# A change to a kernel

A Trainium2 kernel in Tile. Each change is traced through the code before it is run; then its result is given, and at the end why.

## The inputs

From the reference program:

~~~python
D_MODEL = 1024
BATCH = 1
SEQ = 1024
DEPTH = 1
CHUNK = 64
RET_HEADS = 4
RET_QK_DIM = 256
RET_V_DIM = 256
RET_QK = RET_HEADS * RET_QK_DIM
RET_V = RET_HEADS * RET_V_DIM
POOL_WINDOWS = (2, 4, 8, 16)
POOL_GROUPS = 4
POOL_GROUP_DIM = 256
POOL_WIDTH = POOL_GROUPS * POOL_GROUP_DIM
N_BRANCH = 2
IN_WIDTH = 2 * RET_QK + 2 * RET_V + POOL_WIDTH + N_BRANCH * D_MODEL
D_FF = 2816
ROPE_BASE = 10000.0
NORM_EPS = 1e-6
FFN_RES_WEIGHT = 0.5
kernel_name = "hybrid_retention_pool_macaron"
_drawn_inputs = setup_inputs
def setup_inputs(seed: int = 0) -> dict:
    key = jax.random.key(seed)
    ks = jax.random.split(key, 20)
    f32 = jnp.float32
    def nrm(k, shape, fan_in):
        return jax.random.normal(k, shape, f32) * (fan_in ** -0.5)
    def gain(k, shape):
        return 1.0 + 0.02 * jax.random.normal(k, shape, f32)
    return {
        "x": jax.random.normal(ks[0], (BATCH, SEQ, D_MODEL), f32),
        "norm_ffn1": gain(ks[1], (DEPTH, D_MODEL)),
        "ffn1_w_in": nrm(ks[2], (DEPTH, D_MODEL, 2 * D_FF), D_MODEL),
        "ffn1_w_out": nrm(ks[3], (DEPTH, D_FF, D_MODEL), D_FF),
        "norm_mix": gain(ks[4], (DEPTH, D_MODEL)),
        "w_in": nrm(ks[5], (DEPTH, D_MODEL, IN_WIDTH), D_MODEL),
        "gate_bias": 0.02 * jax.random.normal(ks[6], (DEPTH, N_BRANCH, D_MODEL), f32),
        "pool_w": nrm(ks[7], (DEPTH, POOL_GROUPS, POOL_GROUP_DIM, POOL_GROUP_DIM), POOL_GROUP_DIM),
        "pool_scale": gain(ks[8], (DEPTH, POOL_WIDTH)),
        "w_ret_up": nrm(ks[9], (DEPTH, RET_V, D_MODEL), RET_V),
        "w_pool_up": nrm(ks[10], (DEPTH, POOL_WIDTH, D_MODEL), POOL_WIDTH),
        "w_out": nrm(ks[11], (DEPTH, D_MODEL, D_MODEL), D_MODEL),
        "norm_ffn2": gain(ks[12], (DEPTH, D_MODEL)),
        "ffn2_w_in": nrm(ks[13], (DEPTH, D_MODEL, 2 * D_FF), D_MODEL),
        "ffn2_w_out": nrm(ks[14], (DEPTH, D_FF, D_MODEL), D_FF),
        "norm_final": gain(ks[15], (D_MODEL,)),
    }
def setup_inputs(seed=0):
    import zlib
    import numpy as np
    out = dict(_drawn_inputs(seed))
    spreads = {}
    factors = {'norm_ffn1': 5.562,
     'norm_mix': 3.919,
     'gate_bias': 8.0,
     'pool_scale': 20.9,
     'norm_ffn2': 21.38,
     'norm_final': 8.187}
    for name, (base, spread) in spreads.items():
        noise = np.random.default_rng([zlib.crc32(name.encode()), seed]).standard_normal(out[name].shape)
        drawn = base * np.exp(spread * noise) if base else spread * noise
        out[name] = __import__('jax').numpy.asarray(drawn.astype(out[name].dtype))
    for name, factor in factors.items():
        out[name] = (out[name] * factor).astype(out[name].dtype)
    return out
~~~

## The kernel

This version passes the check below.

~~~python
from collections import deque
from contextlib import ExitStack, contextmanager
from itertools import chain
import numpy as np
import concourse.bass as bass
from concourse import mybir
from concourse._compat import with_exitstack
F32 = mybir.dt.float32
F32R = mybir.dt.float32r
AF = mybir.ActivationFunctionType
ALU = mybir.AluOpType
ADD, SUB, MUL = ALU.add, ALU.subtract, ALU.mult
P = 128
S = 1024
D = 1024
KT = D // P
H = S // 2
DFF = 2816
FT = DFF // P
FH = FT // 2
NH = 4
HD = 256
CHUNK = 64
EPS = 1e-6
V_FFN1, V_MIX, V_FFN2, V_FINAL, V_SCALE, V_B0, V_B1 = (i * KT for i in range(7))
NV = 7 * KT
C_ID, C_ONE, C_CNT, C_KDEC, C_QDEC = 0, P, 2 * P, 2 * P + 64, 2 * P + 80
NC = 2 * P + 96
N_MV, N_T4, N_RAW, N_WT, N_TL, N_C2 = 28, 9, 4, 5, 3, 10
LOOK = 4
class Flow:
    def __init__(self):
        self.back, self.rate = deque(), 2
    def run(self, steps):
        ahead = deque()
        for step in chain(steps, [None] * LOOK):
            if step is not None:
                step[0]()
            ahead.append(step)
            if len(ahead) > LOOK:
                done = ahead.popleft()
                if done is not None:
                    done[1]()
                    self.some(self.rate)
    def some(self, n):
        while n and self.back:
            self.back.popleft()()
            n -= 1
    def until(self, ready):
        while not ready():
            self.back.popleft()()
    def add(self, *work):
        self.back.extend(work)
@with_exitstack
def block_kernel(ctx: ExitStack, tc, x, x_tok, vecs, f1_in, f1_out, w_in, pool_w, w_ret, w_pool, w_o,
                 f2_in, f2_out, rope, decay, consts, out):
    nc = tc.nc
    mm = nc.tensor.matmul
    tt = nc.vector.tensor_tensor
    stt = nc.vector.scalar_tensor_tensor
    act = nc.scalar.activation
    copy = nc.scalar.copy
    soon = tc.high_priority
    flow = Flow()
    cp = ctx.enter_context(tc.tile_pool(name="cp", bufs=1))
    sb = ctx.enter_context(tc.tile_pool(name="sb", bufs=1))
    ps = ctx.enter_context(tc.tile_pool(name="ps", bufs=8, space=bass.MemoryType.PSUM))
    dr = ctx.enter_context(tc.tile_pool(name="dr", bufs=1, space=bass.MemoryType.DRAM))
    def mv(name):
        return sb.tile([P, 2, H], F32R, tag="mv", bufs=N_MV, name=name)
    def wt(name):
        return sb.tile([P, 2, 4, P], F32R, tag="wt", bufs=N_WT, name=name)
    def raw(name):
        return sb.tile([P, S], F32, tag="raw", bufs=N_RAW, name=name)
    def tl(name):
        return sb.tile([P, S], F32, tag="tl", bufs=N_TL, name=name)
    def t4(name):
        return sb.tile([P, S], F32, tag="t4", bufs=N_T4, name=name)
    def c2(name):
        return sb.tile([P, H], F32, tag="c2", bufs=N_C2, name=name)
    def bank(name):
        return ps.tile([P, H], F32, tag="ps", name=name)
    def load(dst, src):
        nc.sync.dma_start(dst, src)
    def spill(name, n, width=S):
        return [dr.tile([P, width], F32, tag=f"{name}{i}", name=f"{name}{i}") for i in range(n)]
    def half(t, j):
        return t[:, j * H : (j + 1) * H]
    def flat(w, j, n=4):
        return w[:, j, :n].rearrange("p a b -> p (a b)")
    def split(hi, lo, src):
        copy(hi, src)
        tt(lo, src, hi.bitcast(F32), SUB)
    def split_scaled(hi, lo, src, by):
        act(hi, src, AF.Copy, scale=by)
        stt(lo, src, by, hi.bitcast(F32), MUL, SUB)
    def operand(src, name):
        m = mv(name)
        split(m[:, 0], m[:, 1], src)
        return m
    def weights(src, name):
        w = wt(name)
        n = src.shape[-1] // P
        split(flat(w, 0, n), flat(w, 1, n), src)
        return w
    def mm3(dst, w, m, start, stop):
        mm(dst, w[0], m[0], start=start, stop=False, skip_group_check=True)
        mm(dst, w[0], m[1], start=False, stop=False, skip_group_check=True)
        mm(dst, w[1], m[0], start=False, stop=stop, skip_group_check=True)
    def parts(m, at=slice(None)):
        return m[:, 0, at], m[:, 1, at]
    vec = cp.tile([P, NV], F32, name="vec")
    neg = cp.tile([P, NV], F32, name="neg")
    cst = cp.tile([P, NC], F32, name="cst")
    load(vec, vecs)
    warm = cp.tile([P, 1], F32, name="warm")
    nc.vector.memset(warm, 1.0)
    act(warm, warm, AF.Square)
    nc.vector.tensor_scalar(neg, vec, -1.0, None, MUL)
    ident, ones = cst[:, C_ID : C_ID + P], cst[:, C_ONE : C_ONE + P]
    def inverse_root(sums, n, name):
        m = sums.shape[-1]
        def st(k):
            return sb.tile([P, 8], F32, tag="st", bufs=10, name=f"{name}{k}")[:, :m]
        v, r0, r1, t = st("v"), st("r0"), st("r1"), st("t")
        nc.vector.tensor_scalar(v, sums, 1.0 / n, EPS, MUL, ADD)
        act(r0, v, AF.Sqrt)
        nc.vector.reciprocal(r1, r0)
        tt(t, r1, r1, MUL)
        tt(t, t, v, MUL)
        nc.vector.tensor_scalar(t, t, -0.5, 1.5, MUL, ADD)
        r = sb.tile([P, 8], F32, tag="rt", bufs=3, name=f"{name}r")[:, :m]
        tt(r, r1, t, MUL)
        return r
    def token_sums(ssq, tiles, name):
        sums = bank(f"{name}sum")
        for k, j in enumerate(tiles):
            mm(sums[:, k : k + 1], ssq[:, j * P : (j + 1) * P], ones[:, :1], start=k == 0, stop=True,
               skip_group_check=True)
        return sums[:, : len(tiles)]
    def spread(r, name):
        n = r.shape[-1]
        b = bank(f"{name}b")[:, : n * P]
        dg = c2(f"{name}dg")[:, : n * P]
        for j in range(n):
            nc.vector.tensor_scalar(dg[:, j * P : (j + 1) * P], ident, r[:, j : j + 1], None, MUL)
        mm(b, ones, dg, start=True, stop=True)
        return b
    class Norm:
        def __init__(self, name):
            self.name, self.ssq, self.seen = name, None, set()
        def square(self, mt, tokens, src):
            if self.ssq is None:
                self.ssq = t4(f"{self.name}ssq")
            dst = self.ssq[:, tokens]
            if tokens.start not in self.seen:
                act(dst, src, AF.Square)
                self.seen.update(range(tokens.start, tokens.stop, HD))
            else:
                q = c2(f"{self.name}q{mt}_{tokens.start}")[:, : tokens.stop - tokens.start]
                act(q, src, AF.Square)
                tt(dst, dst, q, ADD)
    class Next(Norm):
        def __init__(self, name, gain, keep=None):
            super().__init__(name)
            self.gain, self.keep = gain, keep
            self.M, self.tiles, self.t1s, self.rb = {}, {}, {}, None
        def quarter(self, mt, tokens, tile):
            src = tile[:, tokens]
            self.tiles[mt, tokens.start // H] = src
            if self.keep is not None:
                load(self.keep[mt][:, tokens], src)
            self.square(mt, tokens, src)
        def put(self, n, i, src, by=None):
            m = mv(f"{self.name}{n}{i}")
            if by is None:
                split(m[:, 0], m[:, 1], src)
            else:
                split_scaled(m[:, 0], m[:, 1], src, by)
            self.M[n, i] = m
        def g(self, mt, v=None):
            v = vec if v is None else v
            return v[:, self.gain + mt : self.gain + mt + 1]
        def r11(self, i):
            self.put("R11", i, self.tiles[i, 0], self.g(i))
        def r12(self, i):
            self.put("R12", i, self.tiles[i, 1], self.g(i))
        def r22(self, i):
            R22 = self.tiles[i + 4, 1]
            act(R22, R22, AF.Copy, scale=self.g(i + 4))
        def t2(self, i):
            R11, R12, R22 = self.tiles[i, 0], self.tiles[i, 1], self.tiles[i + 4, 1]
            t1 = self.t1s[i] = c2(f"{self.name}t1{i}")
            tt(t1, R12, R11, SUB)
            stt(R11, t1, self.g(i, neg), R22, MUL, ADD)
            self.put("T2", i, R11)
        def t1(self, i):
            self.put("T1", i, self.t1s.pop(i), self.g(i))
        def t3(self, i):
            R12, R22 = self.tiles[i, 1], self.tiles[i + 4, 1]
            stt(R12, R12, self.g(i, neg), R22, MUL, ADD)
            self.put("T3", i, R12)
        def r21(self, i):
            self.put("R21", i, self.tiles[i + 4, 0], self.g(i + 4))
        def p22(self, i):
            self.put("R22", i, self.tiles[i + 4, 1])
        def t4_(self, i):
            R21, T2 = self.tiles[i + 4, 0], self.tiles[i, 0]
            stt(R21, R21, self.g(i + 4), T2, MUL, SUB)
            self.put("T4", i, R21)
        def work(self, *steps):
            for f in steps:
                for i in range(4):
                    flow.add(lambda f=f, i=i: f(i))
        def stats(self, sums=None):
            def go():
                r = inverse_root(sums if sums is not None else token_sums(self.ssq, range(8), self.name), D, self.name)
                self.r_tok = r
                rb = t4(f"{self.name}rb")
                for q in range(2):
                    copy(half(rb, q), spread(r[:, 4 * q : 4 * q + 4], f"{self.name}{q}"))
                self.rb = rb
            flow.add(go)
        def operand(self, n, i):
            flow.until(lambda: (n, i) in self.M)
            return self.M[n, i]
        def rms(self):
            flow.until(lambda: self.rb is not None)
            return self.rb
    def strassen(nx, wa, wb, name, evac, end):
        t = {}
        def blocks():
            ra, rb = raw(f"{name}ra"), raw(f"{name}rb")
            load(ra, wa)
            load(rb, wb)
            t.update(L11=half(ra, 0), L12=half(ra, 1), L21=half(rb, 0), L22=half(rb, 1))
        def combine(n, a, b, op):
            t[n] = c2(f"{name}{n}")
            tt(t[n], t[a], t[b], op)
        def prep_w(n):
            def go():
                if n == "L11":
                    blocks()
                elif n == "S2":
                    combine("S1", "L21", "L22", ADD)
                    combine("S2", "S1", "L11", SUB)
                elif n == "S3":
                    combine("S3", "L11", "L21", SUB)
                elif n == "S4":
                    combine("S4", "L12", "S2", SUB)
                t["w", n] = weights(t[n], f"{name}w{n}")
            return go
        def prod(dst, w, m, start, stop):
            for i in range(4):
                mm3(t[dst], parts(t["w", w], i), parts(nx.operand(m, i)), start and i == 0, stop and i == 3)
        def u(n):
            t[n] = c2(f"{name}{n}")
            return t[n]
        def b1():
            t["a"] = bank(f"{name}a")
            prod("a", "L11", "R11", True, False)
            with soon():
                copy(u("p1"), t["a"])
        def b6():
            t["b"] = bank(f"{name}b")
            prod("b", "S2", "T2", True, False)
            with soon():
                tt(u("u2"), t["b"], t["p1"], ADD)
        def b5():
            t["c"] = bank(f"{name}c")
            prod("c", "S1", "T1", True, False)
        def b7():
            prod("b", "S3", "T3", False, False)
            with soon():
                tt(u("u3"), t["b"], t["p1"], ADD)
                evac((1, 1), t["c"], t["u3"])
        def b2():
            prod("a", "L12", "R21", False, True)
            with soon():
                evac((0, 0), t["a"], None)
        def b3():
            prod("c", "S4", "R22", False, True)
            with soon():
                evac((0, 1), t["c"], t["u2"])
        def b4():
            prod("b", "L22", "T4", False, True)
            with soon():
                evac((1, 0), t["b"], t["p1"])
            end()
        return [(prep_w("L11"), b1), (prep_w("S2"), b6), (prep_w("S1"), b5), (prep_w("S3"), b7),
                (prep_w("L12"), b2), (prep_w("S4"), b3), (prep_w("L22"), b4)]
    def in_turn(groups, order=range(7), first=2):
        groups = list(groups)
        steps = [g() for g in groups[:first]]
        for n in order:
            for g in steps:
                yield g[n]
        for g in groups[first:]:
            yield from g()
    def plain(M, nk, src, name, evac):
        t = {}
        for q in range(0, nk, 4):
            def prep(q=q):
                if q == 0:
                    t["raw"] = raw(f"{name}raw")
                    load(t["raw"][:, : nk * P], src)
                t[q] = weights(t["raw"][:, q * P : (q + 4) * P], f"{name}w{q}")
            def body(q=q):
                if q == 0:
                    t["dst"] = [bank(f"{name}d{j}") for j in range(2)]
                for i in range(4):
                    w = parts(t[q], i)
                    m = [parts(M(q + i)[j]) for j in range(2)]
                    first, final = q + i == 0, q + i == nk - 1
                    for j in range(2):
                        mm(t["dst"][j], w[0], m[j][0], start=first, stop=False)
                        mm(t["dst"][j], w[0], m[j][1], start=False, stop=False)
                    for j in range(2):
                        mm(t["dst"][j], w[1], m[j][0], start=False, stop=final)
                if q + 4 == nk:
                    evac(t["dst"])
            yield prep, body
    def ffn_in(nx, w, ops, name, start=None):
        R, T, B, T4 = ops
        hid = {}
        def group(g):
            gate_up = []
            def evac(which, in0, in1):
                if not gate_up:
                    new = tl if start and g == 0 else t4
                    gate_up.extend((new(f"{name}g{g}"), new(f"{name}u{g}")))
                tile, j = which
                dst = half(gate_up[tile], j)
                if in1 is not None:
                    tt(dst, in0, in1, ADD)
                elif nx.rb is not None:
                    tt(dst, in0, half(nx.rb, j), MUL)
                    return
                else:
                    copy(dst, in0)
                flow.add(lambda: tt(dst, dst, half(nx.rms(), j), MUL))
            def end():
                gate, up = gate_up
                def swish():
                    act(gate, gate, AF.Silu)
                def times(j):
                    tt(half(up, j), half(gate, j), half(up, j), MUL)
                flow.add(swish, lambda: times(0), lambda: times(1))
                hid[g] = up
                k = g % FH
                if g < FH:
                    return
                lo, hi, e = hid.pop(k), up, {}
                R11, R12, R21, R22 = half(lo, 0), half(lo, 1), half(hi, 0), half(hi, 1)
                def w1():
                    e["n"], e["m"] = t4(f"{name}n{k}"), c2(f"{name}m{k}")
                    tt(half(e["n"], 0), R12, R11, SUB)
                    tt(half(e["n"], 1), R22, R12, SUB)
                    load(B[k], e["n"])
                def w2():
                    tt(R12, R22, half(e["n"], 0), SUB)
                    load(R[k], lo)
                    load(T[k], hi)
                def w3():
                    tt(e["m"], R21, R12, SUB)
                    load(T4[k], e["m"])
                    done.add(k)
                flow.add(w1, w2, w3)
            if start and g == 0:
                return plain_group(nx, start, f"{name}{g}_", evac, end)
            return lambda: strassen(nx, w[g, 0], w[g, 1], f"{name}{g}_", evac, end)
        done = ops_done[name] = set()
        order = [g for k in range(FH) for g in (k, k + FH)]
        if start:
            return chain(group(0), in_turn((group(g) for g in order[1:]), (0, 4, 1, 2, 3, 5, 6)))
        return in_turn(group(g) for g in order)
    def plain_group(nx, blocks, name, evac, end):
        t, w = {}, {}
        def step(o, i, j):
            def prep():
                if j == 0:
                    w[o, i] = weights(blocks[2 * o + i], f"{name}w{o}{i}")
            def body():
                if i == 0:
                    t[o] = bank(f"{name}{o}{j}")
                for k in range(4):
                    mm3(t[o], parts(w[o, i], k), parts(nx.operand(("R11", "R12", "R21", "R22")[2 * i + j], k)),
                        i == 0 and k == 0, i == 1 and k == 3)
                if i == 1:
                    evac((o, j), t[o], None)
                    if (o, j) == (1, 1):
                        end()
            return prep, body
        return [step(o, i, j) for j in range(2) for i in range(2) for o in range(2)]
    ops_done = {}
    def ffn_out(ops, ready, w, res, name, sink, end, final=False):
        R, T, B, T4 = ops
        t, acc = {}, {}
        S1, S2, S3 = {}, {}, {}
        def kept(store, n, k):
            if k % 2 == 0:
                store[k // 2] = sb.tile([P, S], F32, tag="mv", bufs=N_MV, name=f"{name}{n}{k}")
            return half(store[k // 2], k % 2)
        def both(key, k, src):
            if k % 2 == 0:
                t[key] = (tl if key[0] != "L" else raw)(f"{name}{key}{k}")
                n = min(2, FH - k)
                for z in range(n):
                    load(half(t[key], z), src(k + z))
            return half(t[key], k % 2)
        def p1(k):
            flow.until(lambda: k in ready)
            r = tl(f"{name}r{k}")
            load(r, R[k])
            ra = raw(f"{name}ra{k}")
            load(ra, w[k, :, :S])
            if k == 6:
                for mt in range(KT):
                    acc[mt] = t4(f"{name}acc{mt}")
                    load(acc[mt], res[mt])
            t["x"] = half(ra, 0), half(ra, 1), both("L22a", k, lambda z: w[z, :, 2 * H : 3 * H])
            t["r"] = r
            return half(ra, 0), half(r, 0)
        def p6(k):
            L11, L21, L22 = t["x"]
            s1, s2, s3 = kept(S1, "s1", k), kept(S2, "s2", k), kept(S3, "s3", k)
            tt(s1, L21, L22, ADD)
            tt(s2, s1, L11, SUB)
            tt(s3, L11, L21, SUB)
            return s2, half(t["r"], 1)
        def p2(k):
            r = tl(f"{name}q{k}")
            load(half(r, 0), T[k][:, :H])
            load(half(r, 1), B[k][:, H:])
            t["r"] = r
            L12, s2 = both("L12", k, lambda z: w[z, :, 3 * H :]), half(S2[k // 2], k % 2)
            tt(s2, L12, s2, SUB)
            return L12, half(r, 0)
        def p7(k):
            return half(S3[k // 2], k % 2), half(t["r"], 1)
        def p5(k):
            return half(S1[k // 2], k % 2), both("T1", k, lambda z: B[z][:, :H])
        def p3(k):
            return half(S2[k // 2], k % 2), both("R22", k, lambda z: T[z][:, H:])
        def p4(k):
            return both("L22", k, lambda z: w[z, :, 2 * H : 3 * H]), both("T4", k, lambda z: T4[z])
        bk = {}
        def step(n, f, k, where, start, after):
            o = {}
            def prep():
                L, X = f(k)
                o["w"] = weights(L, f"{name}{n}w{k}")
                o["m"] = operand(X, f"{name}{n}m{k}")
            def body():
                if start and k == 0:
                    for i in range(4):
                        bk[where, i] = bank(f"{name}{n}{where}{i}")
                for i in range(4):
                    mm3(bk[where, i], parts(o["w"], i), parts(o["m"]), start and k == 0, k == FH - 1)
                    if k == FH - 1:
                        after(i)
            return prep, body
        def quarter(mt, j):
            return half(acc[mt], j)
        def onto(mt, j, where, i, last=True):
            q = quarter(mt, j)
            with soon():
                stt(q, bk[where, i], 0.5, q, MUL, ADD)
            if last:
                flow.add(lambda: sink(mt, slice(j * H, (j + 1) * H), acc[mt]))
        def after1(i):
            h = c2(f"{name}p1{i}")
            with soon():
                act(h, bk["a", i], AF.Copy, scale=0.5)
                tt(quarter(i, 1), quarter(i, 1), h, ADD)
            def rest():
                for j in (1, 0):
                    tt(quarter(i + 4, j), quarter(i + 4, j), h, ADD)
            flow.add(rest)
        def after6(i):
            onto(i, 1, "b", i, False)
        def after2(i):
            onto(i, 0, "a", i)
        def after7(i):
            onto(i + 4, 1, "b", i, False)
        def after5(i):
            onto(i + 4, 1, "a", i)
        def after3(i):
            onto(i, 1, "a", i)
            if i == 3:
                end(0)
        def after4(i):
            onto(i + 4, 0, "b", i)
            if i == 3:
                end(1)
        for k in range(FH):
            yield step("p1", p1, k, "a", True, after1)
            yield step("p6", p6, k, "b", True, after6)
        for k in range(FH):
            yield step("p2", p2, k, "a", False, after2)
            yield step("p7", p7, k, "b", False, after7)
        for k in range(FH):
            yield step("p5", p5, k, "a", True, after5)
        for k in range(FH):
            yield step("p3", p3, k, "a", False, after3)
        if not final:
            for k in range(FH):
                yield step("p4", p4, k, "b", False, after4)
            return
        L, X = {}, {}
        def part(i, z):
            tokens = slice(z * HD, (z + 1) * HD)
            q = acc[i + 4][:, tokens]
            with soon():
                stt(q, bk["b", i][:, tokens], 0.5, q, MUL, ADD)
            flow.add(lambda: sink(i + 4, tokens, acc[i + 4]))
            if i == 3:
                end(1 + z)
        def near(k):
            def prep():
                l, r = p4(k)
                L[k], X[k] = (operand(v, f"{name}p4{n}{k}") for v, n in ((l, "w"), (r, "m")))
            def body():
                flow.rate = 1
                for i in range(4):
                    mm3(bk["b", i][:, :HD], parts(L[k], slice(i * P, (i + 1) * P)), parts(X[k], slice(0, HD)), False,
                        k == FH - 1)
                    if k == FH - 1:
                        part(i, 0)
            return prep, body
        def far(i):
            def body():
                flow.rate = 6
                for k in range(FH):
                    mm3(bk["b", i][:, HD:], parts(L[k], slice(i * P, (i + 1) * P)), parts(X[k], slice(HD, H)), False,
                        k == FH - 1)
                part(i, 1)
            return (lambda: None), body
        for k in range(FH):
            yield near(k)
        for i in range(4):
            yield far(i)
    first = Next("n1", V_FFN1)
    xt = {mt: t4(f"x{mt}") for mt in range(KT)}
    ra, rb = raw("ra"), raw("rb")
    lead = half(ra, 0), half(ra, 1), half(rb, 0), half(rb, 1)
    def quarters(j, mts):
        for mt in mts:
            first.tiles[mt, j] = half(xt[mt], j)
            load(first.tiles[mt, j], x[mt, :, j * H : (j + 1) * H])
    load(lead[0], f1_in[0, 0, :, :H])
    quarters(0, range(4))
    load(lead[2], f1_in[0, 1, :, :H])
    load(lead[1], f1_in[0, 0, :, H:])
    quarters(0, range(4, 8))
    load(lead[3], f1_in[0, 1, :, H:])
    quarters(1, range(4))
    quarters(1, range(4, 8))
    load(cst, consts)
    first.work(first.r11, first.r21, first.r12, first.r22, first.p22, first.t2, first.t1, first.t3, first.t4_)
    x_sums = sb.tile([P, 8], F32, tag="ss", bufs=2, name="x_sums")
    def x_square(t):
        r = tl(f"xs{t}")
        load(r, x_tok[t])
        act(r, r, AF.Square, accum_out=x_sums[:, t : t + 1])
    for t in range(8):
        flow.add(lambda t=t: x_square(t))
    first.stats(x_sums)
    ops1 = spill("r", FH), spill("t", FH), spill("b", FH), spill("m", FH, H)
    h1, h2 = spill("h1", KT), spill("h2", KT)
    qs, ks, vs, gs, pooled = (spill(n, KT) for n in ("q", "k", "v", "g", "p"))
    gates = spill("gt", 2 * KT)
    pm, ret = spill("pm", KT), spill("ret", KT)
    def ffn1():
        yield from ffn_in(first, f1_in, ops1, "a", lead)
        yield from ffn_out(ops1, ops_done["a"], f1_out, x, "b", mix.quarter, end1)
    mix = Next("n2", V_MIX, h1)
    def end_of(nx):
        def end(part):
            if part == 0:
                nx.work(nx.r11, nx.r22, nx.t2, nx.t1, nx.t3, nx.p22)
            else:
                nx.work(nx.r21, nx.t4_)
                nx.stats()
        return end
    end1 = end_of(mix)
    tab, stored = {}, set()
    def await_stored(*names):
        flow.until(lambda: stored.issuperset(names))
    def rotary_tables():
        for n, z in (("cos", 0), ("sin", 1)):
            raw_t = tl(f"{n}raw")
            load(raw_t, rope[z])
            tab[n] = t4(n)
            tt(tab[n], raw_t, mix.rms(), MUL)
    def project(kind, n):
        at = {"q": 0, "k": KT, "v": 2 * KT, "g": 3 * KT, "p": 4 * KT, "t": 5 * KT}[kind] + 2 * n
        name = f"{kind}{n}"
        pair = []
        scaled = kind in "gpt"
        def evac(which, in0, in1):
            if not pair:
                pair.extend((t4(f"{name}A"), t4(f"{name}B")))
            tile, j = which
            dst = half(pair[tile], j)
            if in1 is None:
                if scaled:
                    tt(dst, in0, half(mix.rms(), j), MUL)
                else:
                    copy(dst, in0)
                return
            tt(dst, in0, in1, ADD)
            if scaled:
                tt(dst, dst, half(mix.rms(), j), MUL)
        def rotate(j):
            t = {}
            def a():
                if not tab:
                    rotary_tables()
                t["b"], t["c"] = c2(f"{name}b{j}"), c2(f"{name}c{j}")
                t["A"], t["B"] = (half(z, j) for z in pair)
                t["cos"], t["sin"] = half(tab["cos"], j), half(tab["sin"], j)
                tt(t["b"], t["B"], t["sin"], MUL)
                tt(t["c"], t["A"], t["sin"], MUL)
            def b():
                tt(t["A"], t["A"], t["cos"], MUL)
                tt(t["A"], t["A"], t["b"], SUB)
            def c():
                tt(t["B"], t["B"], t["cos"], MUL)
                tt(t["B"], t["B"], t["c"], ADD)
            return a, b, c
        def keep(dst):
            for i, z in enumerate(pair):
                load(dst[2 * n + i], z)
            stored.add(name)
        def swish(i):
            act(pair[i], pair[i], AF.Silu)
            load(gs[2 * n + i], pair[i])
            if i:
                stored.add(name)
        def gate(i):
            z, mt = pair[i], 2 * n + i
            act(z, z, AF.Sigmoid, bias=vec[:, V_B0 + mt : V_B0 + mt + 1])
            load(gates[mt], z)
            if i:
                stored.add(name)
        def window(i):
            win = 2 << n
            t = {}
            def double(step):
                s = t.get("s", pair[i])
                o = t["s"] = t4(f"{name}s{i}_{step}")
                tt(o[:, step:], s[:, step:], s[:, : S - step], ADD)
                copy(o[:, :step], s[:, :step])
            def mean():
                z, s = pair[i], t["s"]
                edge = sb.tile([P, 16], F32, tag="edge", bufs=2, name=f"{name}e{i}")
                tt(edge, s[:, :16], cst[:, C_CNT + 16 * n : C_CNT + 16 * n + 16], MUL)
                tt(edge, edge, z[:, :16], SUB)
                stt(s, s, 1.0 / win, z, MUL, SUB)
                copy(s[:, :16], edge)
                load(pooled[2 * n + i], s)
                if i:
                    stored.add(name)
            return *(lambda b=b: double(1 << b) for b in range(n + 1)), mean
        def end():
            if kind in "qk":
                flow.add(*rotate(0), *rotate(1), lambda: keep(qs if kind == "q" else ks))
                if (kind, n) == heavy[-1]:
                    flow.add(units[0].loads)
            elif kind == "v":
                flow.add(lambda: keep(vs))
            elif kind == "p":
                flow.add(*window(0), *window(1))
            else:
                f = swish if kind == "g" else gate
                flow.add(lambda: f(0), lambda: f(1))
        return lambda: strassen(mix, w_in[at], w_in[at + 1], name, evac, end)
    heavy = [(kind, n) for n in range(4) for kind in "pqk"]
    light = [(kind, n) for kind, m in (("v", 2), ("t", 8), ("g", 4)) for n in range(m)] + [("v", 2), ("v", 3)]
    order = light[:2] + [o for two in zip(heavy, light[2:14]) for o in two] + light[14:]
    def projections():
        for n, step in enumerate(in_turn(project(*o) for o in order)):
            if n == 28:
                flow.rate = 1
            yield step
        flow.rate = 2
    M = {}
    def pool(n):
        Mg, w = {}, []
        def prep():
            await_stored(f"p{n}")
            for i in range(2):
                r = raw(f"pl{n}{i}")
                load(r, pooled[2 * n + i])
                Mg[i] = [operand(half(r, j), f"pl{n}{i}{j}") for j in range(2)]
            r = raw(f"pw{n}")
            load(half(r, 0), pool_w[n])
            w.append(weights(half(r, 0), f"pw{n}"))
        def body():
            for i in range(2):
                mt = 2 * n + i
                dst = [bank(f"px{mt}{j}") for j in range(2)]
                for kt in range(2):
                    for j in range(2):
                        mm3(dst[j], parts(w[0], 2 * kt + i), parts(Mg[kt][j]), kt == 0, kt == 1)
                M[mt] = []
                for j in range(2):
                    m = mv(f"po{mt}{j}")
                    split_scaled(m[:, 0], m[:, 1], dst[j], vec[:, V_SCALE + mt : V_SCALE + mt + 1])
                    M[mt].append(m)
        return prep, body
    def pool_up():
        for mt in range(KT):
            def evac(dst, mt=mt):
                gt = raw(f"pg{mt}")
                await_stored(f"t{(KT + mt) // 2}")
                load(gt, gates[KT + mt])
                for j in range(2):
                    tt(half(gt, j), dst[j], half(gt, j), MUL)
                load(pm[mt], gt)
            yield from plain(M.get, KT, w_pool[mt], f"pu{mt}", evac)
    def fillers():
        for n in range(4):
            yield pool(n)
        yield from pool_up()
    def by_token(get, scale, name):
        slots = []
        for jj in range(2):
            b = bank(f"{name}b{jj}")
            m = mv(f"{name}{jj}")
            for z in range(2):
                for i in range(2):
                    j = 2 * jj + z
                    nc.tensor.transpose(b[:, z * HD + i * P : z * HD + (i + 1) * P], get(i)[:, j * P : (j + 1) * P],
                                        ident)
            for z in range(2):
                sl = slice(z * HD, (z + 1) * HD)
                split_scaled(m[:, 0, sl], m[:, 1, sl], b[:, sl], scale(2 * jj + z))
            slots.append(m)
        return slots
    def col(t, n):
        return t[:, n : n + 1]
    class Unit:
        def __init__(self, h, nh):
            self.h, self.nh, self.name = h, nh, f"{h}{nh}"
        def loads(self):
            await_stored(*(f"{n}{self.h}" for n in "qkv"))
            at = slice(self.nh * H, (self.nh + 1) * H)
            self.src = {}
            for n, spilled in (("v", vs), ("q", qs), ("k", ks)):
                r = self.src[n] = tl(f"{n}{self.name}")
                for i in range(2):
                    load(half(r, i), spilled[2 * self.h + i][:, at])
            if self.nh == 0:
                self.dec = sb.tile([P, H], F32, tag="dec", bufs=1, name=f"dec{self.h}")
                load(self.dec, decay[self.h])
                self.ss = sb.tile([P, 8], F32, tag="ss", bufs=2, name=f"ss{self.h}")
                self.O = {}
        def follow(self, u):
            self.dec, self.ss, self.O, self.state = u.dec, u.ss, u.O, u.state
        def values(self):
            self.V = by_token(lambda i: half(self.src["v"], i), lambda j: col(mix.r_tok, 4 * self.nh + j),
                              f"v{self.name}")
        def keys(self):
            self.kd = by_token(lambda i: half(self.src["k"], i), lambda j: col(cst, C_KDEC + 4 * self.h + j),
                               f"kd{self.h}")
        def operands(self):
            self.Q = [operand(half(self.src["q"], i), f"q{self.name}{i}") for i in range(2)]
            self.K = [operand(half(self.src["k"], i), f"k{self.name}{i}") for i in range(2)]
        def scores(self):
            self.sm = []
            for j in range(4):
                wid = H - j * P
                b = bank(f"s{self.name}{j}")
                for i in range(2):
                    mm3(b[:, :wid], parts(self.K[i], slice(j * P, (j + 1) * P)), parts(self.Q[i], slice(j * P, H)),
                        i == 0, i == 1)
                c = c2(f"sc{self.name}{j}")
                tt(c[:, :wid], b[:, :wid], self.dec[:, :wid], MUL)
                m = sb.tile([P, 2, H], F32R, tag="t4", bufs=N_T4, name=f"sm{self.name}{j}")
                split(m[:, 0, :wid], m[:, 1, :wid], c[:, :wid])
                self.sm.append(m)
        def cell(self, banks, t):
            return banks[t // 2][:, (t % 2) * HD : (t % 2 + 1) * HD]
        def v(self, j, at=None):
            o = (j % 2) * HD
            return parts(self.V[j // 2], slice(o, o + HD))
        def inner(self):
            self.ob = [bank(f"ob{self.name}{z}") for z in range(2)]
            for j in range(4):
                for t in range(j, 4):
                    mm3(self.cell(self.ob, t), parts(self.sm[j], slice((t - j) * P, (t - j + 1) * P)), self.v(j),
                        j == 0 and t % 2 == 0, j == t)
        def across(self):
            if self.nh == 0:
                b = bank(f"st{self.h}")
                for i in range(2):
                    for j in range(4):
                        o = (j % 2) * HD + i * P
                        mm3(b[:, i * HD : (i + 1) * HD], parts(self.kd[j // 2], slice(o, o + P)), self.v(j),
                            i == 0 and j == 0, j == 3)
                self.state = sb.tile([P, 2, H], F32R, tag="t4", bufs=N_T4, name=f"state{self.h}")
                split(self.state[:, 0], self.state[:, 1], b)
            else:
                self.xb = [bank(f"xb{self.h}{z}") for z in range(2)]
                for t in range(4):
                    for i in range(2):
                        mm3(self.cell(self.xb, t), parts(self.Q[i], slice(t * P, (t + 1) * P)),
                            parts(self.state, slice(i * HD, (i + 1) * HD)), i == 0 and t % 2 == 0, i == 1)
        def outputs(self):
            o = self.O[self.nh] = t4(f"o{self.name}")
            tiles = [o[:, t * HD : (t + 1) * HD] for t in range(4)]
            if self.nh == 0:
                for z in range(2):
                    copy(half(o, z), self.ob[z])
            else:
                for t in range(4):
                    act(tiles[t], self.cell(self.xb, t), AF.Copy, scale=col(cst, C_QDEC + 4 * self.h + t))
                for z in range(2):
                    tt(half(o, z), self.ob[z], half(o, z), ADD)
            for t in range(4):
                junk = c2(f"junk{self.name}{t}")
                act(junk[:, :HD], tiles[t], AF.Square, accum_out=col(self.ss, 4 * self.nh + t))
        def normalise(self):
            r = inverse_root(self.ss, HD, f"ir{self.h}")
            for nh in range(2):
                for t in range(4):
                    sl = self.O[nh][:, t * HD : (t + 1) * HD]
                    nc.vector.tensor_scalar(sl, sl, col(r, 4 * nh + t), None, MUL)
        def finish(self):
            for i in range(2):
                await_stored(f"g{self.h}")
                g = tl(f"rg{self.h}{i}")
                load(g, gs[2 * self.h + i])
                for nh in range(2):
                    b = bank(f"ot{self.h}{nh}{i}")
                    for t in range(4):
                        o = t * HD + i * P
                        nc.tensor.transpose(b[:, t * P : (t + 1) * P], self.O[nh][:, o : o + P], ident)
                    tt(half(g, nh), b, half(g, nh), MUL)
                load(ret[2 * self.h + i], g)
    units = [Unit(h, nh) for h in range(NH) for nh in range(2)]
    RET = {}
    def none():
        pass
    def take(kts):
        for kt in kts:
            r = tl(f"ret{kt}")
            load(r, ret[kt])
            RET[kt] = [operand(half(r, j), f"ret{kt}{j}") for j in range(2)]
    def retention():
        filler = fillers()
        def fill(n=1):
            for _ in range(n):
                f = next(filler, None)
                if f is not None:
                    yield f
        yield units[0].operands, units[0].values
        for n, u in enumerate(units):
            after = units[n + 1] if n + 1 < len(units) else None
            def scores(u=u, n=n):
                if u.nh == 1:
                    u.follow(units[n - 1])
                u.scores()
            def rest(u=u, after=after):
                u.inner()
                u.across()
                if after:
                    after.operands()
                u.outputs()
                if u.nh == 1:
                    u.normalise()
            yield none, scores
            if u.nh == 0:
                yield none, u.keys
                if n:
                    yield none, units[n - 1].finish
            yield from fill()
            if after:
                yield after.loads, after.values
            yield none, rest
            yield from fill()
        yield none, lambda: take(range(6))
        yield from fill(2)
        yield none, units[-1].finish
        yield from fill(2)
        yield none, lambda: take((6, 7))
    MG = {}
    def merge():
        for mt in range(KT):
            def evac(dst, mt=mt):
                gt, o = tl(f"rgt{mt}"), tl(f"rpm{mt}")
                load(gt, gates[mt])
                load(o, pm[mt])
                MG[mt] = []
                for j in range(2):
                    tt(half(gt, j), dst[j], half(gt, j), MUL)
                    tt(half(gt, j), half(gt, j), half(o, j), ADD)
                    MG[mt].append(operand(half(gt, j), f"mg{mt}{j}"))
            yield from plain(RET.get, KT, w_ret[mt], f"ru{mt}", evac)
        for mt in (0, 4, 1, 5, 2, 6, 3, 7):
            def evac(dst, mt=mt):
                base, h = tl(f"h1_{mt}"), t4(f"h2_{mt}")
                load(base, h1[mt])
                for j in range(2):
                    tt(half(h, j), dst[j], half(base, j), ADD)
                for j in range(2):
                    flow.add(lambda j=j: ffn2.quarter(mt, slice(j * H, (j + 1) * H), h))
                i = mt - 4
                if i >= 0:
                    flow.add(lambda: ffn2.r11(i), lambda: ffn2.r22(i), lambda: ffn2.t2(i),
                             lambda: ffn2.t1(i))
                if mt == 7:
                    ffn2.work(ffn2.t3)
                    ffn2.stats()
                    ffn2.work(ffn2.r21, ffn2.p22, ffn2.t4_)
            yield from plain(MG.get, KT, w_o[mt], f"wo{mt}", evac)
    ffn2 = Next("n3", V_FFN2, h2)
    ops2 = spill("r2", FH), spill("t2", FH), spill("b2", FH), spill("m2", FH, H)
    class Last(Norm):
        tiles = {}
        def quarter(self, mt, tokens, tile):
            self.tiles[mt] = tile
            self.square(mt, tokens, tile[:, tokens])
        def end(self, part):
            tokens = (slice(H, S), slice(0, HD), slice(HD, H))[part]
            at = {}
            def stats():
                r = inverse_root(token_sums(self.ssq, range(tokens.start // P, tokens.stop // P), f"fin{part}"), D,
                                 f"fin{part}")
                at["b"] = spread(r, f"fin{part}")
            def scale(mt):
                t = self.tiles[mt][:, tokens]
                stt(t, t, vec[:, V_FINAL + mt : V_FINAL + mt + 1], at["b"], MUL, MUL)
                load(out[mt, :, tokens], t)
            flow.add(stats, *(lambda mt=mt: scale(mt) for mt in range(KT)))
    fin = Last("n4")
    flow.run(chain(ffn1(), projections(), retention(), merge(), ffn_in(ffn2, f2_in, ops2, "c"),
                   ffn_out(ops2, ops_done["c"], f2_out, h2, "d", fin.quarter, fin.end, True)))
    flow.some(-1)
def tables():
    f = np.float32
    n = HD // 2
    inv = (f(10000.0) ** (-np.arange(n, dtype=f) / f(n))).astype(f)
    ang = (np.arange(S, dtype=f)[None, :] * inv[:, None]).astype(f)
    rope = np.stack([np.cos(ang), np.sin(ang)]).astype(f)
    m = np.arange(P)[:, None]
    c = np.arange(H)[None, :]
    seen = c // CHUNK >= m // CHUNK
    lg = np.log(1.0 - 2.0 ** (-5.0 - np.arange(NH, dtype=np.float64)))
    decay = np.stack([np.where(seen, np.exp(g * np.abs(c - m)), 0.0) * HD**-0.5 for g in lg]).astype(f)
    consts = np.zeros((P, NC), f)
    consts[:, C_ID : C_ID + P] = np.eye(P)
    consts[:, C_ONE : C_ONE + P] = 1.0
    for w in range(4):
        at = C_CNT + 16 * w
        consts[:, at : at + 16] = 1.0 / np.minimum(np.arange(16) + 1.0, 2.0 * 2**w)
    n = np.arange(P)[:, None] + P * np.arange(4)[None, :]
    for h, g in enumerate(lg):
        consts[:, C_KDEC + 4 * h : C_KDEC + 4 * h + 4] = np.exp(g * (H - 1 - n)) * HD**-0.5
        consts[:, C_QDEC + 4 * h : C_QDEC + 4 * h + 4] = np.exp(g * (n + 1))
    return rope, decay, consts
def lay_out(i):
    def tiles(w):
        k, n = w.shape
        return w.reshape(k // P, P, n // P, P).transpose(2, 1, 0, 3).reshape(n // P, P, k)
    def pairs(w):
        t = tiles(w)
        return np.stack([t[:FT], t[FT:]], axis=1)
    def halves(w):
        t = w.reshape(2, FH, P, 2, H)
        return np.stack([t[0, :, :, 0], t[0, :, :, 1], t[1, :, :, 1], t[1, :, :, 0]], axis=2).reshape(FH, P, 4 * H)
    rope, decay, consts = tables()
    cols = [i["norm_ffn1"], i["norm_mix"], i["norm_ffn2"], i["norm_final"], i["pool_scale"], i["gate_bias"]]
    vecs = np.concatenate([np.asarray(v).reshape(-1, P) for v in cols]).T
    return {
        "x": np.asarray(i["x"]).reshape(S, D).T.reshape(KT, P, S),
        "x_tok": np.asarray(i["x"]).reshape(8, P, D),
        "vecs": vecs,
        "f1_in": pairs(i["ffn1_w_in"][0]),
        "f1_out": halves(i["ffn1_w_out"][0]),
        "w_in": tiles(i["w_in"][0]),
        "pool_w": i["pool_w"][0].reshape(4, 2, P, 2 * P).transpose(0, 2, 1, 3).reshape(4, P, 4 * P),
        "w_ret": tiles(i["w_ret_up"][0]),
        "w_pool": tiles(i["w_pool_up"][0]),
        "w_o": tiles(i["w_out"][0]),
        "f2_in": pairs(i["ffn2_w_in"][0]),
        "f2_out": halves(i["ffn2_w_out"][0]),
        "rope": rope,
        "decay": decay,
        "consts": consts,
    }
def kernel(**inputs):
    import concourse.bacc as bacc
    import concourse.tile as tile
    from concourse.bass_utils import run_bass_kernel_spmd as run
    arrays = {n: np.ascontiguousarray(a) for n, a in lay_out({k: np.asarray(v) for k, v in inputs.items()}).items()}
    nc = bacc.Bacc("TRN2", target_bir_lowering=False, num_devices=1, dynamic_dma_scratch_size=1024)
    args = [nc.dram_tensor(f"in_{n}", a.shape, F32, kind="ExternalInput").ap() for n, a in arrays.items()]
    args.append(nc.dram_tensor("out_0", (KT, P, S), F32, kind="ExternalOutput").ap())
    with tile.TileContext(nc) as tc:
        block_kernel(tc, *args)
    r = run(nc, [{f"in_{n}": a for n, a in arrays.items()}], core_ids=[0])
    return np.ascontiguousarray(r.results[0]["out_0"].reshape(D, S).T).reshape(1, S, D)
~~~

## The check

Each version is built for the chip and then run in the instruction-level simulator with its race detector on. The run must end, and the outputs must be finite and agree with the reference within bounds. A version can fail by a data race, a semaphore race, a deadlock, NaN or inf, wrong values, a read of memory that it has not written, or a refusal by the build. The simulator fills memory that was never written with NaN and refuses most reads of bytes that still belong to an earlier tile. Tile gives a tile its slot at its first write; tiles of one tag take their slots in the order in which the code first writes them, while other ready work may be reordered; a deadlock over slots is found when the kernel is built.

## Change 1, to the kernel above

~~~diff
--- before.py
+++ after.py
@@ -372,7 +372,7 @@
         done = ops_done[name] = set()
         order = [g for k in range(FH) for g in (k, k + FH)]
         if start:
-            return chain(group(0), in_turn((group(g) for g in order[1:]), (0, 4, 1, 2, 3, 5, 6)))
+            return chain(group(0), in_turn((group(g) for g in order[1:]), (0, 4, 1, 2, 3, 5, 6), 3))
         return in_turn(group(g) for g in order)
     def plain_group(nx, blocks, name, evac, end):
         t, w = {}, {}
~~~

### Trace

1. The diff has one hunk, in `ffn_in`. The `in_turn` call of the `start` branch now passes 3 as `first`, where the default was 2. Three Strassen groups of FFN1, instead of two, run interleaved in the order (0,4,1,2,3,5,6). It touches tags `raw` (4 slots), `wt` (5), `c2` (10), `ps` (8) and `t4` (9). No shape or index expression changes. The other users of `in_turn` keep 2.

2. Which groups are these? `FH` = 11, so `order` is 0, 11, 1, 12, 2, ... and `order[1:]` begins 11, 1, 12. `steps = [g() for g in groups[:first]]` builds three step lists. `strassen` allocates nothing when called, so the tiles appear only in the preps and bodies.

3. Does PSUM overflow, with three banks per group? Trips by index: index 0 opens three `a` banks; index 4 runs `b2`, which ends each `a` through `evac((0, 0), t["a"], None)`. Index 1 opens three `b` banks and index 2 three `c` banks, so six stay open once the `a` banks are evacuated. `stats` for the first norm has `x_sums`, so it needs only the two `spread` banks. Six and two make eight, equal to `bufs=8`; this count closes.

4. Does `hid.pop(k)` find its partner? Group 11 pops 0, left by `plain_group`, which is chained before. At index 6 the bodies run 11, 1, 12, so `hid[1]` is set before group 12 pops it. This ordering holds.

5. Are there enough `raw` slots? `blocks()` does `ra, rb = raw(...), raw(...)` and two loads, when `prep_w("L11")` runs. The first writes of the tag in order are: lead ra, rb; group 11 ra, rb; group 1 ra, rb; group 12 ra, rb. The lead pair is released after the four `weights(blocks[2 * o + i], ...)` splits of `plain_group`, so groups 11 and 1 can then fill all four slots. Nothing in the queued norm work or `x_square` uses `raw`. Group 12's pair must therefore wait for a release by group 11 (or by group 1, whose last reads come in the same later trips).

6. When is group 11's pair released? `L11` and `L12` are halves of its `ra`. After `L11`, the `ra` is still read by `weights(t["L12"])` at index 4, by `combine("S2", "S1", "L11", SUB)`, by S3, and by `combine("S4", "L12", "S2", SUB)` at index 5. Its `rb` is read by S1, S3 and finally by `weights(t["L22"])` at index 6. In code order, all of these stand after the index 0 prep of group 12.

7. Could reordering let those readers run ahead of group 12's blocked load? The index 4 read of `L12` goes through `weights`, whose `copy(hi, src)` is the first write of a `wt` tile. The order of first writes in tag `wt` is: four of `plain_group`, wL11 of group 11, wL11 of group 1, wL11 of group 12, then wL12 of group 11. Thus wL12 of group 11 cannot be first written before wL11 of group 12. That one is split from `half(ra, 0)` of group 12, which has no slot yet. The dependence returns to its start: group 12's `ra` waits for group 11's `ra`, whose reader wL12 waits behind wL11 of group 12, which waits for group 12's `ra`.

8. Does another slot break the cycle? `raw` has exactly `N_RAW` = 4 and the lead slots are already counted as reused. Group 1's pair is no help: its own wL12 and wL22 stand still later in the `wt` order. `LOOK = 4` only moves preps ahead of bodies; it keeps the relative order of the preps, so the order found in step 7 stands. With `first` equal to 2, the two pairs fit in four slots and the third group's load comes after every index 6 prep; that explains the constant 4.

9. Remaining tags briefly: three groups also hold more `c2` tiles (p1, S1, S2, u2 per group) against ten slots, together with `t1s` of the norm, and more gate and up tiles in `t4` beside the eight `xt`. These may tighten things further, but both are met after the index 0 preps.

10. Weighing: no wrong operand, no unordered access and no illegal instruction appears. The `raw` and `wt` cycle does not depend on timing; it is set by code order and slot counts, and Tile meets it while scheduling. The forecast is a deadlock over slots found during the build, early in FFN1.

Verdict before the run: it deadlocks (chance of passing: 3 in 100).

### Result

The version deadlocked.

~~~text
DeadlockException: Deadlock detected!
Tile a12_ra_428 (needed by I-430, InstDMACopy from kernel.py::84) is waiting for a slot of tag 'raw' of pool 'sb' (bufs=4); all of that tag's slots are held by a11_ra_384, a11_rb_385, a1_ra_406, a1_rb_407.
Tile dec1_9810 (needed by I-9811, InstDMACopy from kernel.py::84) is waiting for a slot of tag 'dec' of pool 'sb' (bufs=1); all of that tag's slots are held by dec0_9316.
If the tiles on a line above must be live at the same time, raise bufs= for their tag or give some of them another tag.
  line 1002, in kernel: with tile.TileContext(nc) as tc:
~~~

## Trying a fix

Steps 5 to 7 found this fault: `a12_ra_428` is group 12's `ra`, and the four named holders are the pairs of groups 11 and 1, filling `bufs=4`. The `dec1_9810` line, held by `dec0_9316`, is likely only work stalled behind it.

~~~diff
--- before.py
+++ after.py
@@ -228,8 +228,8 @@
             flow.until(lambda: self.rb is not None)
             return self.rb
-    def strassen(nx, wa, wb, name, evac, end):
+    def strassen(nx, wa, wb, name, evac, end, block=raw):
         t = {}
         def blocks():
-            ra, rb = raw(f"{name}ra"), raw(f"{name}rb")
+            ra, rb = block(f"{name}ra"), block(f"{name}rb")
             load(ra, wa)
             load(rb, wb)
@@ -369,5 +369,6 @@
             if start and g == 0:
                 return plain_group(nx, start, f"{name}{g}_", evac, end)
-            return lambda: strassen(nx, w[g, 0], w[g, 1], f"{name}{g}_", evac, end)
+            block = t4 if start and g == FH + 1 else raw
+            return lambda: strassen(nx, w[g, 0], w[g, 1], f"{name}{g}_", evac, end, block)
         done = ops_done[name] = set()
         order = [g for k in range(FH) for g in (k, k + FH)]
~~~

Group 12 takes its pair from `t4`: `ra` gets the ninth slot beside eight `xt`, and `rb` follows when `t4_` releases them. Later `t4` has to serve two blocks, three gates, three ups and the norm's `rb`, 9 in all even if none is released. `c2` holds three each of p1, S2 and u2, leaving one slot of 10 for short-lived tiles; PSUM reaches eight. SBUF size is unchanged. These exact fits are the risk, but no cycle appears in first-write order. Chance of passing: 83 in 100.

The patched version passed the check.

The run confirms that the patch cures the fault at build and that the outputs stay within bounds in the simulator; the patched version was not run on a chip. All three groups still interleave, and no explicit dependence is added; group 12's `rb` now waits for a slot that an `xt` tile gives up. Given up is slack in `t4`: by the forecast's count, these tiles could together fill all 9 slots, and the run does not prove that they do. The second message line's cause was marked likely; its disappearance fits that. FFN2 keeps two groups and needs no change.

## Why change 1 failed

The rule that decides the case comes with the check: tiles of one tag are first written in code order, so a tile whose first write must wait, for a slot or for its source, also holds back later first writes of its tag and whatever is computed from them. The slot counts come from the code. Before the change, the default `first=2` protected these lines: two groups need four `raw` tiles, and the next group's loads come after every index 6 prep.

On a chip. The build stops while the instructions are being ordered, so no program exists and nothing reaches a chip.

The trace in hindsight. The forecast was right, and by the real cause. Step 5 counted the slots and predicted the holders; step 7 decided the case by following the first-write order of `wt`. Both hold. Step 9 left extra pressure on `c2` and `t4` open. The patched version keeps three groups with the same slot counts and builds, so that pressure alone does not stop it, even with a pair moved into `t4`. Its pass also bears out step 3: the eight banks suffice for three groups.

To carry over. When a change interleaves more work groups, multiply the tiles that each group loads in its first prep by the group count, compare with the tag's slots, and follow the releasing readers through the first-write order of every other tag they write.
